# A change to a kernel

A Trainium2 kernel in raw Bass. Each change is traced through the code before it is run; then its result is given, and at the end why.

## The inputs

From the reference program:

~~~python
D_MODEL = 1024
BATCH = 1
SEQ = 256
DEPTH = 2
HEAD_DIM = 64
ROPE_THETA = 10000.0
EPS = 1e-6
Q_BLOCK = 128
A_HEADS = 4
MOBA_BLOCK = 256
MOBA_TOPK = 3
B_HEADS = 8
B_KV_HEADS = 2
WINDOW = 128
C_HEADS = 4
C_HALF = HEAD_DIM // 2
N_BRANCH = 3
D_FF = 2816
CONV_W = 3
A_W = A_HEADS * HEAD_DIM
B_QW = B_HEADS * HEAD_DIM
B_KVW = B_KV_HEADS * HEAD_DIM
C_W = C_HEADS * HEAD_DIM
IN_SIZES = (A_W, A_W, A_W, B_QW, B_KVW, B_KVW, C_W, C_W, C_W, N_BRANCH * D_MODEL)
IN_COLS = sum(IN_SIZES)
SPLIT_POINTS = tuple(np.cumsum(IN_SIZES)[:-1].tolist())
RWKV_HEADS = 8
RWKV_HEAD_DIM = 64
RWKV_WIDTH = RWKV_HEADS * RWKV_HEAD_DIM
DECAY_LORA = 64
AAA_LORA = 64
GATE_LORA = 128
RWKV_GN_EPS = 64e-5
RWKV_COLS = 3 * RWKV_WIDTH + DECAY_LORA + AAA_LORA + GATE_LORA
CONF_WIDTH = 256
CONF_CONV_WIDTH = 31
CONF_COLS = 2 * CONF_WIDTH
SHORT_WIDTH = 256
SHORT_CONV_WIDTH = 3
SHORT_COLS = 3 * SHORT_WIDTH
N_BRANCHES = 3
GATE_COLS = N_BRANCHES * D_MODEL
N_EXPERTS = 8
TOP_K = 2
def setup_inputs(seed=0):
    out = dict(first_inputs(seed))
    for name, value in second_inputs(seed + 1).items():
        if name != "x":
            out[name + "_2"] = value
    return out
def setup_inputs(seed=0):
    import zlib
    import numpy as np
    out = dict(_drawn_inputs(seed))
    spreads = {}
    factors = {'qn_a': 7.883,
     'kn_a': 8.0,
     'qn_b': 8.0,
     'kn_b': 8.0,
     'sinks': 7.046,
     'qn_c': 3.396,
     'kn_c': 3.256,
     'subln': 3.274,
     'conv_b': 4.725,
     'rwkv_w2_2': 8.0,
     'rwkv_a0_2': 5.546,
     'rwkv_k_k_2': 43.535,
     'rwkv_k_a_2': 7.489,
     'rwkv_ln_g_2': 30.483,
     'rwkv_ln_b_2': 29.517,
     'conf_dw_b_2': 5.206,
     'conf_ln_g_2': 21.696,
     'conf_ln_b_2': 23.408}
    for name, (base, spread) in spreads.items():
        noise = np.random.default_rng([zlib.crc32(name.encode()), seed]).standard_normal(out[name].shape)
        drawn = base * np.exp(spread * noise) if base else spread * noise
        out[name] = __import__('jax').numpy.asarray(drawn.astype(out[name].dtype))
    for name, factor in factors.items():
        out[name] = (out[name] * factor).astype(out[name].dtype)
    return out
~~~

## The kernel

This version passes the check below. Parts that the changes do not touch are left out, as marked.

~~~python
from contextlib import ExitStack
import numpy as np
import concourse.bass as bass
from concourse import mybir
F32 = mybir.dt.float32
F32R = mybir.dt.float32r
ALU = mybir.AluOpType
ACT = mybir.ActivationFunctionType
AX = mybir.AxisListType
P = 128
SEQ = 256
TB = SEQ // P
D = 1024
KT = D // P
DEPTH = 2
FF = 2816
FJ = FF // 256
N_EXP = 8
MORE = 3
# ... lines 20 to 24 left out
ALPHA = (2.0 * DEPTH) ** 0.25
# ... lines 26 to 38 left out
FFN_0 = MIX2_0 + MIX2
MIX2_1 = FFN_0 + FFN
MOE_0 = MIX2_1 + MIX2
N_UNITS = MOE_0 + N_EXP * FFN
# ... lines 43 to 49 stand in the diff
    for j in range(FJ):
        order += [("gate", j), ("up", j)]
        if j:
            order.append(("down", j - 1))
    return order + [("down", FJ - 1)]
def moe_order():
    order = []
    for j in range(FJ):
        order += [("near", j), ("far", j)]
# ... lines 59 to 61 left out
BRANCHES = {"b1": [(c, b) for c in range(4) for b in (0, 1)] + [(c, 2) for c in range(4)],
            "b2": [(c, b) for c in range(4) for b in (1, 2)] + [(c, 0) for c in range(4)]}
FFN_UNIT = {key: n for n, key in enumerate(ffn_order())}
class Rotation:
    def __init__(self, early, late, turnover):
        self.at = [i % early if i < turnover else (i - turnover) % late for i in range(FFN)]
        assert [self.at[i] for i in range(-late, 0)] == list(range(late))
        self.uses = [self.at.count(b) for b in range(early)]
    def nth(self, i):
# ... lines 71 to 87 left out
MOE_UNIT = {key: n for n, key in enumerate(moe_order())}
class Names:
    def __init__(self):
        self.at, self.size = {}, 0
    def add(self, name, width):
        self.at[name] = (self.size, width)
# ... lines 94 to 113 left out
CST = const_names()
class Steps:
    def __init__(self, sem, known, where):
        self.sem, self.known, self.where = sem, known, where
        self.now, self.steps, self.kind, self.start = 0, {}, "once", 0
    def done(self, *key):
        key = self._named(key)
        self.now += 1
        self.steps[key] = (self.kind, self.now - self.start)
        return self.sem, 1
# ... lines 124 to 132 left out
    def of(self, *key):
        last = self._named(key)
        key = last if last in self.steps or last in self.known else key
        return self.sem, self._value(*(self.steps.get(key) or self.known.get(key, ("once", 1))))
    def before(self, *key):
        return self.sem, self._value(*self.known.get(key, ("turn", 1)), lag=1)
    def last(self):
        return self.sem, self._value(self.kind, self.now - self.start)
    def same(self, key, as_key):
        self.steps[self._named(key)] = self.steps[self._named(as_key)]
    def enter(self):
        self.kind, self.start = "turn", self.now
        self.steps["base"] = self.now
    def again(self):
        self.steps["per"] = self.now - self.start
        self.now = self.start
    def leave(self):
        self.kind, self.start = "after", self.now
# ... lines 151 to 156 stand in the diff
            return ctx.enter_context(nc.sbuf_tensor(name, [P, -(-width // 8) * 8], F32))[:, 0:width]
        where = {"turn": None, "turns": None, "last": False}
        def steps(name):
            return Steps(ctx.enter_context(nc.semaphore(name)), known.get(name, {}), where)
# ... lines 161 to 163 left out
        cst = sb("cst", CST.size)
        norm_rows = sb("norm_rows", 2 * D)
# ... lines 166 to 169 left out
        gates = sb("gates", 24 * SEQ)
# ... lines 171 to 175 left out
        Z = sb("Z", 21504)
        z_at = nc.sbuf_base - 4 * 21504
        def rounded(name, at, width, base=None):
# ... lines 179 to 200 left out
        banks = [ctx.enter_context(nc.psum_tensor(f"bank{i}", [P, 512], F32))[:, :] for i in range(8)]
# ... lines 202 to 204 left out
        def ct(name, i=0, n=None):
            a, w = CST.at[name]
            return cst[:, a + i:a + (w if n is None else i + n)]
        small_at = {}
        def sm(name, width):
            if name not in small_at:
                used = sum(w for _, w in small_at.values())
                assert used + width <= 512
                small_at[name] = (used, width)
            a, w = small_at[name]
            return small[:, a:a + w]
        s_swapped = [ctx.enter_context(nc.semaphore(f"halves_swapped{b}")) for b in range(2)]
        T = steps("matmul_done")
# ... lines 218 to 223 stand in the diff
        s_x = [ctx.enter_context(nc.semaphore(f"x{tb}_loaded")) for tb in range(TB)]
        s_norm_rows = ctx.enter_context(nc.semaphore("norm_rows_loaded"))
        s_group_rows = ctx.enter_context(nc.semaphore("group_rows_loaded"))
        s_out = ctx.enter_context(nc.semaphore("out_stored"))
# ... lines 228 to 233 stand in the diff
        def home(h):
            return ring[:, h * UNIT:(h + 1) * UNIT] if h < RING else Z[:, 13312 + (h - RING) * UNIT:13312 + (h - RING + 1) * UNIT]
        def slot(u):
# ... lines 237 to 368 left out
        xr = xres.rearrange("p (b n) -> p b n", b=TB)
        xk = xT.rearrange("p (k n) -> p k n", k=KT)
        yk = yT.rearrange("p (k n) -> p k n", k=KT)
        gk = gates.rearrange("p (k n) -> p k n", k=24)
        hid = gates[:, 0:1024].rearrange("p (b c n) -> p b c n", b=2, c=2)
        act = gates[:, 1024:2048].rearrange("p (b n) -> p b n", b=2)
        cg = gates[:, 2048:3072].rearrange("p (b c n) -> p b c n", b=2, c=2)
        cv = gates[:, 3072:4096].rearrange("p (b c n) -> p b c n", b=2, c=2)
        act_m, hid_m = (gates[:, a:a + 512].rearrange("p (b n) -> p b n", b=2) for a in (0, 512))
        y_hi, y_lo = rounded("y_hi", 1024, D, gates_at), rounded("y_lo", 1024 + D, D, gates_at)
        pick = gates[:, 3072:3328].rearrange("p (b n) -> p b n", b=TB)
# ... lines 380 to 391 stand in the diff
        wa, pg = rkv[:, 12, :], rkv[:, 13, :]
        conf = Z[:, 3584:4608].rearrange("p (t n) -> p t n", n=SEQ)
        short = Z[:, 4608:6144].rearrange("p (t n) -> p t n", n=SEQ)
        a_ = Z[:, 6144:7168].rearrange("p (t n) -> p t n", n=SEQ)
        b_ = Z[:, 7168:8192].rearrange("p (t n) -> p t n", n=SEQ)
        tm = Z[:, 8192:11264].rearrange("p (x b n) -> p x b n", x=3, b=TB)
        rwo = Z[:, 11264:12288].rearrange("p (b n) -> p b n", b=TB)
        gram = Z[:, 12288:14336].rearrange("p (h n) -> p h n", h=8)
# ... lines 400 to 423 left out
        def grow(v, shape, axis):
            return v.unsqueeze(axis).broadcast_to(shape)
        def load_turns(eng):
            eng.wait_ge(*V.of("turns"))
            where["turns"] = eng.value_load(turn_cells[0:1, 0:1], min_val=N_EXP - 1, max_val=N_EXP - 1 + MORE)
        @block.sync
        def _(sp):
            x_rows, out_rows = (d.rearrange("(b p) n -> p b n", p=P) for d in (x_d, out_d))
            sp.dma_start(xr[:, 0, :], x_rows[:, 0, :]).then_inc(s_x[0], 16)
# ... lines 433 to 436 left out
            sp.dma_start(xr[:, 1, :], x_rows[:, 1, :]).then_inc(s_x[1], 16)
            n_main = {1: LAYER1, 2: 2 * LAYER1, 3: FFN_0 + FFN, 4: MOE_0}[n_stages]
            ffn_starts = [l * LAYER1 + N_IN1 + N_PROJ + N_OUT for l in range(DEPTH)] + [FFN_0]
            def swap_halves(l, i):
                c, m = QK_PAIRS[i]
                sp.wait_ge(*pair_copied(l, i))
                if i >= 2:
                    sp.wait_ge(*G.of("roped", l, i - 2))
# ... lines 445 to 464 left out
            if n_stages == 4:
# ... lines 466 to 472 left out
                def turn(n, peeled, expert, next_expert):
                    where["turn"] = n
                    for i in range(2, FFN + 2):
                        user = MOE_SLOT.last_user(i)
                        if user >= 2:
                            sp.wait_ge(*V.of("moe_lo", user))
                        elif peeled:
                            sp.wait_ge(*(V.of("first_lo", user) if user >= 0 else first_free(i)))
                        else:
                            sp.wait_ge(*V.before("moe_lo", user % FFN))
                        if i < FFN:
                            load(i, expert)
                        else:
                            load(i - FFN, next_expert)
# ... lines 487 to 507 left out
        def _(pe):
# ... lines 509 to 571 left out
            def rows_split(j, n, key):
                last = j == FJ - 1
# ... lines 574 to 613 left out
            def project_out(l, blk, u0):
                at = 8 * BRANCHES[blk][0][1]
                steps = [(n, c, tb, half) for n in range(2) for c in range(2) for tb in range(TB) for half in range(2)]
# ... lines 617 to 992 left out
            if n_stages == 4:
# ... lines 994 to 999 left out
                mm(three[:, 2, :], ct("ones"), sel[:, 1, 0:8], start=False, stop=True).then_inc(*T.done("places"))
# ... lines 1001 to 1007 left out
                def scatter(tb, out):
                    for half in range(2):
                        for y in (y_hi, y_lo):
                            r = mm(out[half], pickT[:, tb * P:(tb + 1) * P], y[:, half * 512:(half + 1) * 512],
                                   start=(y is y_hi), stop=(y is y_lo))
                    return r
                def turn(n, peeled, last=False):
                    where["turn"] = n
                    def up(kind, j):
# ... lines 1017 to 1019 left out
                        else:
                            pe.wait_ge(*(V.of("first_lo", i) if peeled else V.before("moe_lo", i)))
# ... lines 1022 to 1026 left out
                        r.then_inc(*T.done("moe_unit", i))
                        T.same((f"moe_{kind}", j), ("moe_unit", i))
                    def turn_hidden(j):
                        pe.wait_ge(*V.of("moe_hidden", j))
                        if j:
                            pe.wait_ge(*V.of("hT", j - 1))
# ... lines 1033 to 1047 stand in the diff
                                    r = mm(banks[half], a[:, j % 2, c * P:(c + 1) * P],
                                           moe_part(b, i)[:, c * D + half * 512:c * D + (half + 1) * 512],
                                           start=(j == 0 and c == 0 and a is hT_hi and b is w_hi),
                                           stop=(j == FJ - 1 and c == 1 and b is w_lo))
                        r.then_inc(*T.done("moe_unit", i))
                        T.same(("moe_down", j), ("moe_unit", i))
                    for j in range(FJ):
                        if j == 0:
                            pe.wait_ge(*(V.of("xe0", 0) if peeled else V.before("xe", 0)))
                        elif j >= 2:
                            pe.wait_ge(*V.of("moe_hidden", j - 2))
                        up("near", j)
# ... lines 1060 to 1078 stand in the diff
                            r.then_inc(*T.done("pickT"))
                        if j == 4 and not last:
                            pe.wait_ge(*V.of("pick"))
                            for tb in range(TB):
                                r = mm(banks[7][:, 256:257], pick[:, tb, :], ct("token", tb, 1), start=(tb == 0), stop=(tb == TB - 1))
# ... lines 1084 to 1090 stand in the diff
                            if k % 4 == 3:
                                r.then_inc(*T.done("gather", k // 4))
                    turn_hidden(FJ - 1)
                    down(FJ - 2)
                    down(FJ - 1)
                T.enter()
                turn(0, True)
# ... lines 1098 to 1103 left out
                pe.wait_ge(*V.of("pickT"))
                pe.wait_ge(*V.of("last_y", 1))
                for tb in range(TB):
                    scatter(tb, banks[2 + 4 * tb:4 + 4 * tb]).then_inc(*T.done("last_scattered", tb))
        @block.scalar
        def _(sc):
# ... lines 1110 to 1117 left out
            def x_block_out(tb, k):
# ... lines 1119 to 1121 left out
                act_(xk[:, k:k + 2, at], src, ACT.Copy).then_inc(*A.done("x_block", tb, k))
            def x_hi_out(tag, l, tb, gain, dst=x_hi, ks=range(KT)):
                for k in ks:
# ... lines 1125 to 1128 left out
                    if gain:
                        act_(dst[:, k, at], src[:, k % 2, :], ACT.Copy, scale=pr(gain, k)).then_inc(*A.done("x_hi", tag, l, tb, k))
                    elif k % 2:
                        act_(dst[:, k - 1:k + 1, at], src, ACT.Copy).then_inc(*A.done("x_hi", tag, l, tb, k))
            def tokens_out(tag, l, u):
                sc.wait_ge(*T.of("unit", u))
                act_(first_tokens, banks[3], ACT.Copy).then_inc(*A.done("first_tokens", tag, l))
            def out_split(o0, n, free):
# ... lines 1137 to 1139 left out
                act_(out_hi[n], slot(o0 + n), ACT.Copy).then_inc(*A.done("hi", o0 + n))
            def sum_split(blk, l, n):
                sc.wait_ge(*V.of("merged", blk, l, 8 + n))
                at = 8 * BRANCHES[blk][0][1] + 2 * n
                act_(sum_hi[:, 2 * n:2 * n + 2, :], gk[:, at:at + 2, :], ACT.Copy).then_inc(*A.done("sum_hi", blk, l, n))
            def ffn_split(f0, n):
# ... lines 1146 to 1148 left out
                act_(part(w_hi, n), slot(f0 + n), ACT.Copy).then_inc(*A.done("hi", f0 + n))
# ... lines 1150 to 1159 left out
            def rms_sum(tag, l, tb, half, ready):
# ... lines 1161 to 1164 left out
                if half:
                    sc.wait_ge(*A.last())
# ... lines 1167 to 1338 left out
            def mixer(l, u0):
# ... lines 1340 to 1411 left out
                for p in range(TB):
# ... lines 1413 to 1432 left out
                    for cc in range(2):
# ... lines 1434 to 1436 left out
                        act_(xs[ch, :], banks[0][ch, :], ACT.Copy).then_inc(*A.done("xs", l, c))
                        fill(sum(CHUNK_FILL[:2]))
                        sc.wait_ge(*T.of("o", l, c))
                        act_(rwo[ch, p, :], banks[2][ch, :], ACT.Copy).then_inc(*A.done("o", l, c))
# ... lines 1441 to 1472 left out
            if n_stages == 4:
                mixer(1, MIX2_1)
                for i in range(2):
                    sc.wait_ge(*moe_loaded(i, 0))
                    act_(moe_part(w_hi, i), moe_slot(i), ACT.Copy).then_inc(*A.done("first_hi", i))
# ... lines 1478 to 1481 left out
                for i in range(2):
                    sc.wait_ge(*T.of("gather0", i))
                    act_(flat(xe_hi[:, 4 * i:4 * i + 4, :]), banks[2 + i], ACT.Copy).then_inc(*A.done("xe0", i))
                def y_high(half, key):
                    act_(y_hi[:, half * 512:(half + 1) * 512], banks[half], ACT.Copy, scale=sm("slot_weight", 1)).then_inc(*key)
                def turn(n, peeled, last=False):
                    where["turn"] = n
                    order = moe_order()
                    def hT(j):
                        sc.wait_ge(*T.of("turned_hidden", j))
                        if j >= 2:
                            sc.wait_ge(*T.of("moe_down", j - 2))
                        elif not peeled:
# ... lines 1495 to 1506 stand in the diff
                            sc.wait_ge(*(moe_loaded(i, n) if i < FFN else moe_loaded(i - FFN, n + 1)))
                            user = MOE_PART.last_user(i)
                            if user >= 0:
                                sc.wait_ge(*T.of("moe_unit", user))
                            elif not peeled:
                                sc.wait_ge(*T.before("moe_unit", user % FFN))
                            act_(moe_part(w_hi, at), moe_slot(at), ACT.Copy).then_inc(*A.done("moe_hi", at))
                        kind, j = order[i - 2]
                        if kind == "far":
                            sc.wait_ge(*T.of("moe_far", j))
                            if j >= 2:
                                sc.wait_ge(*V.of("moe_hidden", j - 2))
                            elif not peeled:
                                sc.wait_ge(*V.before("moe_hidden", FJ - 1))
# ... lines 1521 to 1529 stand in the diff
                            for x in range(0 if last else 2):
                                sc.wait_ge(*T.of("gather", x))
                                act_(flat(xe_hi[:, 4 * x:4 * x + 4, :]), banks[2 + x], ACT.Copy).then_inc(*A.done("xe", x))
                            hT(FJ - 1)
                A.enter()
                turn(0, True)
                A.again()
                load_turns(sc)
                with sc.Fori(1, where["turns"]) as n:
                    turn(n, False)
# ... lines 1540 to 1546 stand in the diff
                    layer_norm_sum("ln2", 1, tb)
        @block.vector
        def _(ve):
            where["last"] = False
            v = nc.vector
            def own():
                ve.wait_ge(*V.last())
# ... lines 1554 to 1619 left out
            def rms_apply(tag, l, tb):
                ve.wait_ge(*G.of("rstd", tag, l, tb))
# ... lines 1622 to 1654 left out
            def merge(blk, l, ns=range(12)):
                first = BRANCHES[blk][0][1]
# ... lines 1657 to 1925 left out
            def mixer(l, u0):
# ... lines 1927 to 1980 left out
                v.tensor_tensor(flat(a_), flat(kk), flat(t2), ALU.mult).then_inc(*V.done("at", l))
# ... lines 1982 to 2025 left out
                before = Filler(lambda n, q: None, lambda n: None)
# ... lines 2027 to 2178 left out
            if n_stages == 4:
# ... lines 2180 to 2188 left out
                sel, place, wgt = (every[:, 2 * i:2 * i + 2, :] for i in range(3))
# ... lines 2190 to 2195 left out
                v.tensor_reduce(sm("negtop", 2), lv, AX.X, ALU.max, negate=True).then_inc(*V.done("negtop"))
                fs, es = (grow(lv, [P, TB, 8, 8], axis) for axis in (2, 3))
                tie = grow(ct("tie").rearrange("p (e f) -> p e f", e=8), [P, TB, 8, 8], 1)
                v.tensor_tensor(eq_, fs, es, ALU.is_equal).then_inc(*V.done("eq"))
                v.tensor_tensor(gt_, fs, es, ALU.is_gt).then_inc(*V.done("gt"))
# ... lines 2201 to 2203 left out
                v.tensor_tensor(gt_, gt_, eq_, ALU.add).then_inc(*V.done("rank"))
                own()
                v.tensor_reduce(sm("rank", 16).rearrange("p (b e) -> p b e", b=TB), gt_, AX.X, ALU.add).then_inc(*V.done("rank"))
                own()
                rk = sm("rank", 16).rearrange("p (b e) -> p b e", b=TB)
                v.tensor_scalar(sel[:, :, 0:8], rk, 1.5, None, ALU.is_lt).then_inc(*V.done("selected"))
# ... lines 2210 to 2214 left out
                v.tensor_reduce(sm("wsum", 2), wv, AX.X, ALU.add).then_inc(*V.done("wsum"))
# ... lines 2216 to 2221 left out
                v.tensor_copy(place[:, :, 0:8], banks[1][:, 0:16].rearrange("p (b e) -> p b e", b=TB))\
                    .then_inc(*V.done("place"))
                v.tensor_scalar(sm("full", 8), banks[1][:, 16:24], P + 0.5, None, ALU.is_gt).then_inc(*V.done("full"))
                own()
                def one_hot(dst, n, times, key):
                    for tb in range(TB):
                        which = tables[:, 0:48] if times == "sel" else tables[:, 96:144]
                        at = bass.ds(n + 24 * tb, 1)
                        v.tensor_scalar(dst[:, tb, :], ct("slots"), tables[:, 48:96][:, at], which[:, at],
                                        ALU.is_equal, ALU.mult).then_inc(*V.done(key))
                ve.wait_ge(*V.of("place"))
# ... lines 2233 to 2239 left out
                v.tensor_tensor_scan(sm("nth", 8), ct("ones", 0, 8), sm("full", 8), 0.0, ALU.mult, ALU.add)\
                    .then_inc(*V.done("nth"))
                own()
                v.tensor_scalar(turn_cells[:, 0:1], sm("nth", 8)[0:1, 7:8], float(N_EXP - 1), None, ALU.add)\
                    .then_inc(*V.done("cells"))
                v.tensor_scalar(turn_cells[:, 1 + MORE:2 + MORE], sm("nth", 8)[0:1, 7:8], 0.0, None, ALU.mult)\
# ... lines 2246 to 2249 left out
                for q in range(MORE):
                    v.scalar_tensor_tensor(out=mine[:, q, :], in0=sm("nth", 8), scalar=q + 1.0, in1=sm("full", 8),
                                           op0=ALU.is_equal, op1=ALU.mult).then_inc(*V.done("mine"))
                own()
                v.tensor_tensor(which, mine, grow(ct("slots", 0, 8), [P, MORE, 8], 1), ALU.mult).then_inc(*V.done("which"))
# ... lines 2255 to 2258 left out
                v.tensor_reduce(sm("whom", MORE), which, AX.X, ALU.add).then_inc(*V.done("whom"))
# ... lines 2260 to 2263 left out
                v.tensor_copy(turn_cells[:, 1:1 + MORE], sm("whom", MORE)[0:1, :]).then_inc(*V.done("cells"))
                v.tensor_scalar(place[:, :, 8:8 + MORE], place[:, :, 8:8 + MORE], -float(P), None, ALU.add)\
                    .then_inc(*V.done("cells"))
                V.same(("turns",), ("cells",))
                xe_low("xe0", "xe0")
                def y_low(half, key):
# ... lines 2270 to 2299 stand in the diff
                                .then_inc(*V.done("moe_lo", at))
                        kind, j = order[i - 2]
                        if kind == "far":
# ... lines 2303 to 2305 left out
                            elif not peeled:
                                ve.wait_ge(*T.before("turned_hidden", FJ - 1))
                            v.tensor_tensor(hid_m[:, j % 2, :], act_m[:, j % 2, :], banks[4 + j % 2][:, 256:512], ALU.mult)\
# ... lines 2309 to 2319 stand in the diff
                                one_hot(pick, n + 1, "sel", "pick")
# ... lines 2321 to 2329 stand in the diff
                                xe_low("xe", "xe")
                            hT(FJ - 1)
                V.enter()
                turn(0, True)
                V.again()
                load_turns(ve)
                with ve.Fori(1, where["turns"]) as n:
                    turn(n, False)
# ... lines 2338 to 2344 stand in the diff
                    y_low(half, V.done("last_y", half))
                own()
                def add_last(tb, half, total):
                    d = xr[:, tb, half * 512:(half + 1) * 512]
# ... lines 2349 to 2351 left out
            V.steps[("final",)] = (V.kind, V.now - V.start)
        @block.gpsimd
        def _(po):
            where["last"] = False
            g = nc.gpsimd
            def own():
                po.wait_ge(*G.last())
# ... lines 2359 to 2361 left out
            def rms(tag, l):
                for tb in range(TB):
                    po.wait_ge(*V.of("rms", tag, l, tb))
                    power(sm("rstd", 2)[:, tb:tb + 1], sm("ms", 2)[:, tb:tb + 1], G.done("rstd", tag, l, tb))
            def block1(l):
                rms("b1", l)
                def roped(i):
# ... lines 2369 to 2371 left out
                    po.wait_ge(*halves_swapped(l, i))
                    g.tensor_tensor(halves(q), halves(q), grow(ct("cos" + dim), [P, m, SEQ], 1), ALU.mult).then_inc(*G.done("cosq", l, i))
                    own()
                    po.wait_ge(*V.of("rotsin", l, i))
                    g.tensor_tensor(q, q, rot[:, i % 2, 0:w], ALU.add).then_inc(*G.done("roped", l, i))
# ... lines 2377 to 2382 left out
            def ln(tag, l, key):
                for tb in range(TB):
                    po.wait_ge(*V.of("lnvar", tag, l, tb))
                    power(sm("rstd", 2)[:, tb:tb + 1], sm("ms", 2)[:, tb:tb + 1], G.done("lnrstd", tag, l, tb))
                po.wait_ge(*V.of(key, l, TB - 1))
# ... lines 2388 to 2391 left out
            def load_group_rows(l):
                g.dma_start(group_rows, rows_d[l, 4 * D:4 * D + 1024].partition_broadcast(P)).then_inc(s_group_rows, 16)
            def mixer(l, u0):
                def group_rstd(tb):
                    po.wait_ge(*V.of("gms", l, tb))
                    var = sm("gvar", 16)[:, 8 * tb:8 * tb + 8]
                    power(var, var, G.done("grstd", l, tb))
                def masked(p, lv, gg):
                    hs = slice(4 * gg, 4 * gg + 4)
                    g.tensor_tensor(off[:, hs, :], gram[:, hs, BA], grow(ct("levels", lv * 64, 64), [P, 4, 64], 1), ALU.mult)\
                        .then_inc(*G.done("off", l, p, lv, gg))
                if l == 0:
                    po.wait_ge(s_par, 32)
                    po.wait_ge(s_const, 32)
                po.wait_ge(*V.of("cum", l))
                g.tensor_tensor(flat(t2), flat(t1), flat(t0), ALU.subtract).then_inc(*G.done("cumex", l))
                for p in range(TB):
                    for gg in range(2):
                        hs = slice(4 * gg, 4 * gg + 4)
                        po.wait_ge(*V.of("first", l, p, gg))
                        po.wait_ge(*V.of("gram", l, p, 1, gg))
                        if p:
                            po.wait_ge(*T.of("o", l, 1))
                        else:
                            po.wait_ge(*V.of("bonus", l))
                            po.wait_ge(*V.of("ends", l))
                        ident4 = grow(ct("unit"), [P, 4, 64], 1)
                        g.tensor_tensor(tri[:, hs, :], tri[:, hs, :], ident4, ALU.add).then_inc(*G.done("tri1", l, p, gg))
                        masked(p, 0, gg)
                        inv = invs[0]
                        g.tensor_tensor(inv[:, hs, :], gram[:, hs, BA], grow(ct("near"), [P, 4, 64], 1), ALU.mult)\
                            .then_inc(*G.done("inv1", l, p, gg))
                        own()
                        g.tensor_tensor(inv[:, hs, :], inv[:, hs, :], ident4, ALU.add).then_inc(*G.done("first", l, p, gg))
                    for lv in range(5):
                        for gg in range(2):
                            if lv:
                                po.wait_ge(*T.of("lev", l, p, lv - 1, gg))
# ... lines 2430 to 2435 left out
            g.memset(mh, -0.5).then_inc(*G.done("minus_half"))
# ... lines 2437 to 2439 left out
            if n_stages >= 3:
                mixer(0, MIX2_0)
                po.wait_ge(*V.of("gb", 0))
                load_group_rows(1)
                ln("ln2", 0, "x2")
            if n_stages == 4:
                load_norm_rows(1, 0)
                mixer(1, MIX2_1)
# ... lines 2448 to 2467 stand in the diff
    i, j = np.meshgrid(np.arange(P), np.arange(P), indexing="ij")
    c["ident"] = (i == j).astype(f)
    c["ones64"] = (i // 64 == j // 64).astype(f)
    c["ones32"] = (i // 32 == j // 32).astype(f)
    c["mean256"] = np.full((P, P), 1.0 / 256, f)
    for dim in (64, 32):
        half = dim // 2
        sign = np.where(np.arange(P) % 2 == 0, -1.0, 1.0).astype(f)[:, None]
# ... lines 2476 to 2520 left out
    at = [0]
# ... lines 2522 to 2593 left out
~~~

## The check

Each version is built for the chip and then run in the instruction-level simulator with its race detector on. The run must end, and the outputs must be finite and agree with the reference within bounds. A version can fail by a data race, a semaphore race, a deadlock, NaN or inf, wrong values, a read of memory that it has not written, or a refusal by the build. The simulator fills memory that was never written with NaN and refuses most reads of bytes that still belong to an earlier tile. The race detector takes semaphore waits and drains, with what follows from them, as order. Queue order serves between TensorE's matmuls and transposes, except in the row-tile case below; on another engine it does not order a compute instruction's write after an earlier compute instruction's read, whatever the distance. It also counts as data races, when nothing orders them, two engines on one PSUM bank and 32-partition quadrant, reads included; two matmuls from different row tiles of one tiling mode into one bank and quadrant; and two Pool instructions in which different Q7 cores both read or both write the same 16 partitions, the cores being counted from each operand's start partition. A wait on an engine's compute instruction covers its earlier compute instructions. Most reads of SBUF or PSUM bytes last written under another tensor's name are refused, padding included.

## Change 1, to the kernel above

~~~diff
--- before.py
+++ after.py
@@ -43,7 +43,6 @@
 RING = 4
 MOE_RING, MOE_RING_LATE, MOE_TURNOVER = 6, 5, 18
 MOE_SPLIT, MOE_SPLIT_LATE, MOE_SPLIT_TURNOVER = 4, 3, 24
-SCATTER = (3, 5)
 SPLIT = 3
 def ffn_order():
     order = []
@@ -151,6 +150,7 @@
         self.where["turn"], self.where["last"] = self.where["turns"], True
 def emit(nc, known, stream, par_d, cst_d, rows_d, x_d, out_d, n_stages):
     turn_rows_d = nc.dram_tensor("turn_rows", (SEQ, D), F32).ap()
+    slot_rows_d = nc.dram_tensor("slot_rows", (1 + N_EXP + MORE, P, D), F32).ap()
     ctx = ExitStack()
     with ctx:
         def sb(name, width):
@@ -218,6 +218,7 @@
         A = steps("scalar_done")
         V = steps("vector_done")
         G = steps("pool_done")
+        L = steps("last_turn_rows_found")
         s_head = ctx.enter_context(nc.semaphore("head_loaded"))
         s_const = ctx.enter_context(nc.semaphore("const_loaded"))
         s_par = ctx.enter_context(nc.semaphore("par_loaded"))
@@ -228,6 +229,8 @@
         s_rows_kept = ctx.enter_context(nc.semaphore("rows_kept"))
         s_rows_asked = ctx.enter_context(nc.semaphore("rows_asked"))
         s_gathered = ctx.enter_context(nc.semaphore("rows_gathered"))
+        s_slots_kept = ctx.enter_context(nc.semaphore("slot_rows_kept"))
+        s_slots_back = [ctx.enter_context(nc.semaphore(f"slot_rows_back{tb}")) for tb in range(TB)]
         s_slot = [ctx.enter_context(nc.semaphore(f"slot{i}_loaded")) for i in range(RING + 2)]
         s_moe_slot = [ctx.enter_context(nc.semaphore(f"moe_slot{i}_loaded")) for i in range(MOE_RING)]
         block = ctx.enter_context(nc.Block())
@@ -380,12 +383,19 @@
         pickw = gates[:, 3328:3584].rearrange("p (b n) -> p b n", b=TB)
         pickT = rounded("pickT", 3584, TB * P, gates_at)
         pickw_sum = gates[:, 3840:4096]
-        moe_acc = gates[:, 4096:6144].rearrange("p (b n) -> p b n", b=TB)
+        y_rows = gates[:, 4096:4096 + D]
+        slot_tables = {"slot_row": (0, 16), "slot_over": (16, 16), "slot_hot": (32, 16), "slot_first": (48, 8), "slot_more": (56, 8),
+                       "slot_end": (64, 1), "slot_kept": (72, 2 * TB), "slot_at": (80, 2 * TB), "slot_share": (88, 2 * TB)}
+        def slot_table(name):
+            a, w = slot_tables[name]
+            return gates[:, 3072 + a:3072 + a + w]
+        slot_rows = [[gates[:, 5120:5120 + D], Z[:, 12288:12288 + D]], [gates[:, a:a + D] for a in (1024, 1024 + D)]]
         xe_hi, xe_lo = (rounded(n, a, KT * P).rearrange("p (k n) -> p k n", k=KT)
                         for n, a in (("xe_hi", 13440), ("xe_lo", 14464)))
         hT_hi, hT_lo = (rounded(n, a, 512).rearrange("p (b n) -> p b n", b=2) for n, a in (("hT_hi", 15488), ("hT_lo", 16000)))
         turn_rows = Z[:, 12288:12288 + D]
-        row_at = ctx.enter_context(nc.sbuf_tensor("row_at", [P, 8], mybir.dt.uint32))[:, 0:1]
+        row_at_and_back = ctx.enter_context(nc.sbuf_tensor("row_at", [P, 8], mybir.dt.uint32))
+        row_at, rows_back_at = row_at_and_back[:, 0:1], row_at_and_back[:, 1:1 + 2 * TB]
         turn_cells = ctx.enter_context(nc.sbuf_tensor("turn_cells", [1, 2 + MORE], mybir.dt.int32))[:, :]
         rkv = Z[:, 0:3584].rearrange("p (t n) -> p t n", n=SEQ)
         r_, k_, v_ = rkv[:, 0:4, :], rkv[:, 4:8, :], rkv[:, 8:12, :]
@@ -1033,15 +1043,13 @@
                         for c in range(2):
                             r = nc.tensor.transpose(banks[6][:, c * P:(c + 1) * P], hid_m[:, j % 2, c * P:(c + 1) * P],
                                                     ct("ident"))
-                            if c == 0 and peeled and j in SCATTER:
-                                r.then_inc(*T.done("scattered", SCATTER.index(j)))
                         r.then_inc(*T.done("turned_hidden", j))
                     def down(j):
                         i = MOE_UNIT[("down", j)]
                         pe.wait_ge(*V.of("moe_lo", i))
                         pe.wait_ge(*V.of("hT", j))
                         if j == 0:
-                            pe.wait_ge(*V.of("y", 1))
+                            pe.wait_ge(*A.of("y", 1))
                         for c in range(2):
                             for half in range(2):
                                 for a, b in ((hT_hi, w_hi), (hT_lo, w_hi), (hT_hi, w_lo)):
@@ -1060,19 +1068,11 @@
                         if j == 0:
                             pe.wait_ge(*(V.of("xe0", 1) if peeled else V.before("xe", 1)))
                         up("far", j)
-                        if j - 1 in SCATTER and not peeled:
-                            tb = SCATTER.index(j - 1)
-                            pe.wait_ge(*(V.of("acc", 0) if tb else V.before("pickT")))
-                            if tb == 0:
-                                pe.wait_ge(*V.of("y", 1))
-                            scatter(tb, banks[2:4]).then_inc(*T.done("scattered", tb))
                         if j:
                             turn_hidden(j - 1)
                         if j >= 2:
                             down(j - 2)
-                        if j == 8:
-                            if not last:
-                                pe.wait_ge(*V.of("row_at"))
+                        if j == 8 and last:
                             pe.wait_ge(*V.of("pickw"))
                             for tb in range(TB):
                                 r = nc.tensor.transpose(banks[7][:, tb * P:(tb + 1) * P], pickw[:, tb, :], ct("ident"))
@@ -1084,7 +1084,6 @@
                             r.then_inc(*T.done("row_at"))
                     if not last:
                         pe.wait_ge(s_gathered, n * 16 + 16)
-                        pe.wait_ge(*V.of("acc", 1))
                         for k in range(KT):
                             r = nc.tensor.transpose(banks[2 + k // 4][:, (k % 4) * P:(k % 4 + 1) * P],
                                                     turn_rows[:, k * P:(k + 1) * P], ct("ident"))
@@ -1495,12 +1494,12 @@
                             sc.wait_ge(*T.before("moe_down", FJ - 1))
                         act_(hT_hi[:, j % 2, :], banks[6][:, 0:256], ACT.Copy).then_inc(*A.done("hT", j))
                     for half in range(2):
+                        at = slice(half * 512, (half + 1) * 512)
                         if peeled:
-                            act_(y_hi[:, half:half + 1], ct("ones", 0, 1), ACT.Copy).then_inc(*A.done("y", half))
+                            act_(y_rows[:, half:half + 1], ct("ones", 0, 1), ACT.Copy).then_inc(*A.done("y", half))
                         else:
-                            sc.wait_ge(*T.before("scattered", 1))
                             sc.wait_ge(*T.before("moe_down", FJ - 1))
-                            y_high(half, A.done("y", half))
+                            act_(y_rows[:, at], banks[half], ACT.Copy).then_inc(*A.done("y", half))
                     for i in range(2, FFN + 2):
                         at = i % FFN
                         if i < FFN or not last:
@@ -1521,9 +1520,8 @@
                             act_(act_m[:, j % 2, :], banks[4 + j % 2][:, 0:256], ACT.Silu).then_inc(*A.done("moe_silu", j))
                             if j:
                                 hT(j - 1)
-                            if j == 9:
+                            if j == 9 and last:
                                 sc.wait_ge(*T.of("pickT"))
-                                sc.wait_ge(*V.of("y", 1))
                                 act_(pickw_sum, banks[7][:, 0:256], ACT.Copy, accum_out=sm("slot_weight", 1))\
                                     .then_inc(*A.done("slot_weight"))
                         if (kind, j) == ("down", FJ - 3):
@@ -1540,7 +1538,7 @@
                 A.leave()
                 turn(where["turns"], False, True)
                 sc.wait_ge(*T.of("moe_down", FJ - 1))
-                sc.wait_ge(*T.of("scattered", 1))
+                sc.wait_ge(*V.of("slots_added", 1))
                 for half in range(2):
                     y_high(half, A.done("last_y", half))
                 for tb in range(TB):
@@ -2270,30 +2268,60 @@
                     at = slice(half * 512, (half + 1) * 512)
                     v.scalar_tensor_tensor(out=y_lo[:, at], in0=banks[half], scalar=sm("slot_weight", 1),
                                            in1=y_hi[:, at].bitcast(F32), op0=ALU.mult, op1=ALU.subtract).then_inc(*key)
+                def find_slot_rows():
+                    row, over, hot = (slot_table(n).rearrange("p (b e) -> p b e", b=TB) for n in ("slot_row", "slot_over", "slot_hot"))
+                    rank = sm("rank", 16).rearrange("p (b e) -> p b e", b=TB)
+                    experts = ct("slots", 0, 8)
+                    v.tensor_scalar(slot_table("slot_first"), experts, float(P), float(P), ALU.mult, ALU.add).then_inc(*L.done("slot_first"))
+                    v.tensor_scalar(slot_table("slot_more"), experts, -float(P), float(P * (N_EXP - 2)), ALU.mult, ALU.add)\
+                        .then_inc(*L.done("slot_more"))
+                    v.tensor_scalar(over, place[:, :, 0:8], P - 0.5, None, ALU.is_gt).then_inc(*L.done("slot_over"))
+                    v.tensor_scalar(slot_table("slot_end"), sm("nth", 8)[:, 7:8], float(P), P * N_EXP - 0.5, ALU.mult, ALU.add)\
+                        .then_inc(*L.done("slot_end"))
+                    ve.wait_ge(*L.last())
+                    v.scalar_tensor_tensor(out=slot_table("slot_more"), in0=sm("nth", 8), scalar=float(P), in1=slot_table("slot_more"),
+                                           op0=ALU.mult, op1=ALU.add).then_inc(*L.done("slot_more"))
+                    v.tensor_tensor(row, place[:, :, 0:8], grow(slot_table("slot_first"), [P, TB, 8], 1), ALU.add).then_inc(*L.done("slot_row"))
+                    ve.wait_ge(*L.last())
+                    v.tensor_tensor(over, over, grow(slot_table("slot_more"), [P, TB, 8], 1), ALU.mult).then_inc(*L.done("slot_over"))
+                    ve.wait_ge(*L.last())
+                    v.tensor_tensor(row, row, over, ALU.add).then_inc(*L.done("slot_row"))
+                    ve.wait_ge(*L.last())
+                    for k in range(2):
+                        for name, of in (("slot_at", row), ("slot_share", wgt[:, :, 0:8])):
+                            v.scalar_tensor_tensor(out=hot, in0=rank, scalar=float(k), in1=of, op0=ALU.is_equal, op1=ALU.mult)\
+                                .then_inc(*L.done("slot_hot"))
+                            ve.wait_ge(*L.last())
+                            v.tensor_reduce(slot_table(name)[:, TB * k:TB * k + TB], hot, AX.X, ALU.add).then_inc(*L.done(name))
+                            ve.wait_ge(*L.last())
+                    v.tensor_scalar(slot_table("slot_kept"), slot_table("slot_at"), slot_table("slot_end"), None, ALU.is_lt)\
+                        .then_inc(*L.done("slot_kept"))
+                    ve.wait_ge(*L.last())
+                    v.tensor_tensor(slot_table("slot_share"), slot_table("slot_share"), slot_table("slot_kept"), ALU.mult)\
+                        .then_inc(*L.done("slot_share"))
+                    v.scalar_tensor_tensor(out=slot_table("slot_at"), in0=slot_table("slot_at"), scalar=-float(P),
+                                           in1=slot_table("slot_kept"), op0=ALU.add, op1=ALU.mult).then_inc(*L.done("slot_at"))
+                    ve.wait_ge(*L.last())
+                    v.tensor_scalar(rows_back_at, slot_table("slot_at"), float(P), None, ALU.add).then_inc(*L.done("rows_back_at"))
+                def add_slot_rows(tb):
+                    first, second = slot_rows[tb]
+                    share = slot_table("slot_share")
+                    ve.wait_ge(s_slots_back[tb], 32)
+                    ve.wait_ge(*L.of("rows_back_at"))
+                    v.tensor_scalar(first, first, share[:, tb:tb + 1], None, ALU.mult).then_inc(*V.done("slots_scaled", tb))
+                    own()
+                    v.scalar_tensor_tensor(out=first, in0=second, scalar=share[:, TB + tb:TB + tb + 1], in1=first,
+                                           op0=ALU.mult, op1=ALU.add).then_inc(*V.done("slots_added", tb))
+                    own()
                 def turn(n, peeled, last=False):
                     where["turn"] = n
                     order = moe_order()
-                    def accumulate(tb):
-                        ve.wait_ge(*T.of("scattered", tb))
-                        for half in range(2):
-                            d = moe_acc[:, tb, half * 512:(half + 1) * 512]
-                            if peeled:
-                                v.memset(d, 0.0).then_inc(*V.done("acc", tb))
-                            else:
-                                v.tensor_tensor(d, d, banks[2 + half], ALU.add).then_inc(*V.done("acc", tb))
                     def hT(j):
                         ve.wait_ge(*A.of("hT", j))
                         v.tensor_tensor(hT_lo[:, j % 2, :], banks[6][:, 0:256], hT_hi[:, j % 2, :].bitcast(F32), ALU.subtract)\
                             .then_inc(*V.done("hT", j))
                     for i in range(2, FFN + 2):
                         at = i % FFN
-                        if i == 4:
-                            for half in range(2):
-                                ve.wait_ge(*A.of("y", half))
-                                if peeled:
-                                    v.tensor_copy(y_lo[:, half:half + 1], ct("ones", 0, 1)).then_inc(*V.done("y", half))
-                                else:
-                                    y_low(half, V.done("y", half))
                         if i < FFN or not last:
                             ve.wait_ge(*A.of("moe_hi", at))
                             v.tensor_tensor(moe_part(w_lo, at), moe_slot(at), moe_part(w_hi, at).bitcast(F32), ALU.subtract)\
@@ -2309,11 +2337,9 @@
                                 .then_inc(*V.done("moe_hidden", j))
                         if kind == "far" and j:
                             hT(j - 1)
-                            if j - 1 in SCATTER:
-                                accumulate(SCATTER.index(j - 1))
-                            if j == 7:
-                                if not peeled:
-                                    ve.wait_ge(*T.before("pickT"))
+                            if j == 1 and last:
+                                find_slot_rows()
+                            if j == 7 and last:
                                 one_hot(pickw, n, "wgt", "pickw")
                             if j == 2 and not last:
                                 ve.wait_ge(*(T.of("gather0", 1) if peeled else T.before("gather", 1)))
@@ -2321,9 +2347,8 @@
                             if j == 5 and not last:
                                 ve.wait_ge(*T.of("row_at"))
                                 v.tensor_copy(row_at, banks[7][:, 256:257]).then_inc(*V.done("row_at"))
-                            if j == 9:
+                            if j == 9 and last:
                                 ve.wait_ge(*A.of("slot_weight"))
-                                ve.wait_ge(*T.of("scattered", 1))
                                 v.tensor_scalar(pickT, banks[7][:, 0:256], 0.0, None, ALU.is_gt).then_inc(*V.done("pickT"))
                         if (kind, j) == ("down", FJ - 3):
                             if not last:
@@ -2338,7 +2363,8 @@
                 V.leave()
                 turn(where["turns"], False, True)
                 for tb in range(TB):
-                    v.scalar_tensor_tensor(out=xr[:, tb, :], in0=xr[:, tb, :], scalar=ALPHA, in1=moe_acc[:, tb, :],
+                    add_slot_rows(tb)
+                    v.scalar_tensor_tensor(out=xr[:, tb, :], in0=xr[:, tb, :], scalar=ALPHA, in1=slot_rows[tb][0],
                                            op0=ALU.mult, op1=ALU.add).then_inc(*V.done("res2", 1, tb))
                 for half in range(2):
                     ve.wait_ge(*A.of("last_y", half))
@@ -2448,20 +2474,38 @@
                 for tb in range(TB):
                     g.dma_start(turn_rows_d[tb * P:(tb + 1) * P, :], xr[:, tb, :]).then_inc(s_rows_kept, 16)
                 po.wait_ge(s_rows_kept, 16 * TB)
-                def turn(n):
-                    where["turn"] = n
+                def keep_slot_rows(n):
+                    po.wait_ge(*A.of("y", 1))
+                    g.dma_start(slot_rows_d[n], y_rows).then_inc(s_slots_kept, 16)
+                def gather_turn(n):
                     po.wait_ge(*V.of("row_at"))
                     g.sem_inc(s_rows_asked, 1)
                     g.indirect_dma_start(turn_rows, None, turn_rows_d, bass.IndirectOffsetOnAxis(ap=row_at, axis=0))\
                         .then_inc(s_gathered, 16)
-                turn(0)
+                where["turn"] = 0
+                gather_turn(0)
                 load_turns(po)
                 with po.Fori(1, where["turns"]) as n:
-                    turn(n)
+                    where["turn"] = n
+                    keep_slot_rows(n)
+                    po.wait_ge(s_slots_kept, n * 16)
+                    gather_turn(n)
                 where["turn"], where["last"] = where["turns"], True
+                keep_slot_rows(where["turns"])
+                po.wait_ge(s_slots_kept, where["turns"] * 16)
+                po.wait_ge(*L.of("rows_back_at"))
+                po.wait_ge(*T.before("gather", 1))
+                po.wait_ge(*T.of("moe_unit", MOE_UNIT[("far", 7)]))
+                g.sem_inc(s_rows_asked, 1)
+                slots_d = slot_rows_d.rearrange("t p n -> (t p) n")
+                for tb in range(TB):
+                    for k in range(2):
+                        at = rows_back_at[:, TB * k + tb:TB * k + tb + 1]
+                        g.indirect_dma_start(slot_rows[tb][k], None, slots_d, bass.IndirectOffsetOnAxis(ap=at, axis=0))\
+                            .then_inc(s_slots_back[tb], 16)
                 ln("ln2", 1, "x2")
             G.steps[("final",)] = (G.kind, G.now - G.start)
-    return {"matmul_done": T.steps, "scalar_done": A.steps, "vector_done": V.steps, "pool_done": G.steps}
+    return {"matmul_done": T.steps, "scalar_done": A.steps, "vector_done": V.steps, "pool_done": G.steps, "last_turn_rows_found": L.steps}
 def constants():
     f = np.float32
     c = {}
~~~

### Trace

1. The diff, hunk by hunk.
 - `SCATTER` goes.
 - DRAM `slot_rows_d`, 12 blocks of 128x1024, is added.
 - Step counter `L` is added.
 - `s_slots_kept` and two `s_slots_back` are added.
 - `moe_acc` (gates 4096:6144) becomes `y_rows` (gates 4096:5120). `slot_tables` take gates 3072:3160. `slot_rows` take gates 5120:6144, Z 12288:13312, gates 1024:2048 and gates 2048:3072. `rows_back_at` takes columns 1:5 of the `row_at` tensor.
 - PE: in-turn scatters go; `down(0)` waits on `A.of("y", 1)`; pickw transposes run only in the last turn; `V.of("acc", 1)` goes before gather.
 - Scalar: banks 0 and 1 are copied unscaled into `y_rows`; slot_weight is last-turn only; the tail waits on `V.of("slots_added", 1)`.
 - Vector: `find_slot_rows`, `add_slot_rows`; `accumulate` and in-turn `y_low` go; `res2` reads `slot_rows[tb][0]`.
 - Pool: `keep_slot_rows` stores each turn; four indirect gathers at the end.
 - The returned dict gains `L`.

2. Do the row numbers point at the right blocks? Turn n copies turn n-1's banks into `y_rows`, and Pool stores block n. So expert e (turn e) lies in block e+1. `slot_first` = 128e+128, so row = place+128(e+1). For an over-full expert, `slot_more` = -128e+768+128*nth, giving place+896+128*nth. With place = 128+q and nth = 1 this is 128*9+q, and turn 8 is stored in block 9. The numbers agree.

3. Which rows count as kept? `slot_end` = 128*nth_total+1023.5. With nth_total = 0, turns is 7, blocks 1 to 7 are stored, and rows up to 1023 are kept. Block 8 would be the last turn's own output, which `last_scattered` adds. Unkept rows become (at-128)*0+128 = 128, block 1, which is written. Block 0 is never written and never addressed. The largest stored block is turns = 10, inside 12.

4. Can ACT overwrite `y_rows` while the store still reads it? The store of turn n increments `s_slots_kept`. Pool runs `po.wait_ge(s_slots_kept, n * 16)` (n=1: 16; n=6: 96) before `gather_turn(n)`. PE waits on `s_gathered` at n*16+16, transposes, then runs `down(FJ-1)`. ACT in turn n+1 waits on `T.before("moe_down", FJ - 1)` before its write. The DMA's full count is therefore in the chain, and the reuse is ordered. In turn 0 only two columns are written and nothing is stored from them.

5. Banks 0 and 1: does accumulation restart before the copy is done? `down(0)` waits on `A.of("y", 1)`, the second of the two ACT copies, which covers the first. Vector no longer reads these banks inside a turn. At turn 0, Vector's earlier reads of bank 1 come before its `moe_lo` and `hT` increments, which `down(0)` also awaits.

6. Banks 2 and 3 without the `acc` wait: the scatters that shared them are gone. Gather n+1 follows `V.before("xe", 1)` (turn 0: `xe0`), waited for at j=0. Bank 7 column 256 without the `row_at` wait at j=8: Pool issues the gather after `V.of("row_at")` and PE then waits for `s_gathered`, so the next write is ordered. In the last turn the pickw transposes into bank 7 follow the same chain from the turn before.

7. `find_slot_rows` runs at j=1 of the last turn. Its writes at gates 3072:3160 reuse `pick`, last read by PE at j=4 of the preceding turn, well before that turn's gather and last downs. Each dependent operation has `ve.wait_ge(*L.last())`. The operands are SBUF fp32, with uint32 as an output cast as for `row_at`. Pool reads `rows_back_at` after `L.of("rows_back_at")`. `_named` and `_value` are in left-out lines; no fault shows from the printed ones.

8. The gathered rows' destinations: Z 12288:13312 is `turn_rows`, whose last PE reads are covered by `T.before("gather", 1)`. Gates 5120:6144 has no printed MoE user. Gates 1024:3072 is free until the tail now that in-turn `y_hi` and `y_lo` writes are gone. Each `s_slots_back[tb]` receives two DMAs and is awaited at 32, the full count of both. The loads are ordered before `add_slot_rows`.

9. What do gates 1024:2048 hold at the tail? `slot_rows[1][0]` is `gates[:, 1024:2048]`. `y_hi` is `rounded("y_hi", 1024, D, gates_at)`, the same 4096 bytes per partition under another name. Vector at tb=1: `slots_scaled`, `own()`, then `slots_added` 1 writes `first`, `own()`, and only then `v.scalar_tensor_tensor(out=xr[:, tb, :], ..., in1=slot_rows[tb][0], ...)` with done `("res2", 1, 1)`. That `res2` reads all 1024 columns of gates 1024:2048 after the `slots_added` increment.

10. Does ACT wait for that read? Its tail is `sc.wait_ge(*T.of("moe_down", FJ - 1))`, `sc.wait_ge(*V.of("slots_added", 1))`, then directly `y_high(half, ...)`, writing `y_hi` columns 0:512 and 512:1024. The wait is met at the increment before `res2` 1. The PE wait is on matmuls that do not depend on `res2`. Vector's closing `own()` holds only Vector. The Trainium skill's overview states that the engines run in parallel and synchronise only through semaphores, so nothing orders ACT's write of gates 1024:1536 (then 1536:2048) after Vector's read of them.

11. Could `y_lo` close it? `y_low` runs on Vector after `A.of("last_y", half)`, hence after ACT's write, and gives ACT nothing. With tb=0 there is no clash, since `slot_rows[0][0]` is at 5120. The overlap is confined to tb=1, where ACT and `res2` are released by the same completion.

12. Weighing: row arithmetic, store reuse and bank reuse close. The unordered pair is `res2` 1 reading gates 1024:2048 against `y_high` writing `y_hi`. It is missing on every schedule, whichever engine is quicker. If ACT is quick, wrong values or a refused foreign-name read could also follow, but the expected first report is a data race on those bytes.

Verdict before the run: it fails with a data race (chance of passing: 5 in 100).

### Result

The version read memory that it had not written, or went out of bounds.

~~~text
RuntimeError: Attempt to read data for sbuf tensor gates (id: 13) accessed memory that's potentially conflicting with
  - y_hi_70 (line 179, 
~~~

## Trying a fix

Steps 9 and 10 found it: the refused read of `gates` is likely `res2` 1 over columns 1024:2048, and `y_hi_70` names the bytes `y_high` wrote first. The message is cut after "line 179". The ACT tail must wait for `res2` 1, under a key later reuse cannot move.

~~~diff
--- before.py
+++ after.py
@@ -1539,5 +1539,5 @@
                 turn(where["turns"], False, True)
                 sc.wait_ge(*T.of("moe_down", FJ - 1))
-                sc.wait_ge(*V.of("slots_added", 1))
+                sc.wait_ge(*V.of("slot_rows_read"))
                 for half in range(2):
                     y_high(half, A.done("last_y", half))
@@ -2367,4 +2367,5 @@
                     v.scalar_tensor_tensor(out=xr[:, tb, :], in0=xr[:, tb, :], scalar=ALPHA, in1=slot_rows[tb][0],
                                            op0=ALU.mult, op1=ALU.add).then_inc(*V.done("res2", 1, tb))
+                V.same(("slot_rows_read",), ("res2", 1, 1))
                 for half in range(2):
                     ve.wait_ge(*A.of("last_y", half))
~~~

ACT now writes `y_hi` only after `res2` 1 has completed, so its read of gates 1024:2048 precedes the write. `res2` needs nothing from the ACT tail, so no cycle arises. The alias is taken before `add_last`, whose left-out key may repeat `res2`, and adds no increment. The remaining risks are the left-out key handling and a second fault that the refused read hid; both look smaller than the chance of passing. Chance of passing: 82 in 100.

The patched version passed the check.

The run confirms that making ScalarE wait for `res2` 1 lets the version pass; a chip run was not made. It is a cure, since the write now follows the read of the shared columns. It gives up the overlap of `y_high` with that instruction. That `add_last` may repeat the `res2` key was a guess at left-out lines.

## Why change 1 failed

The rule that decides the case is the check's own: most reads of SBUF or PSUM bytes last written under another tensor's name are refused, and this one was. Before the change `res2` read `moe_acc` at gates 4096:6144, apart from `y_hi`, so ScalarE needed no wait for it.

A chip would be exposed too, not run: the Trainium skill's overview says engines run in parallel and only semaphores order them, so `res2` could add scaled expert output in place of the weighted sum of the gathered rows.

The trace in hindsight. Steps 9 and 10 found the pair and the wait that fails to separate it. Step 12 went wrong on the report: "the expected first report is a data race on those bytes". It ranked the foreign-name read as something that could "also follow" without weighing it against the check's rule that such a read is refused. Step 9 had already established two names for one range, and steps 10 and 11 that one increment releases both engines, so a refusal at the read was as much in view as a race report. That ScalarE's write would come first was not certain from the code, but step 12 did not compare the two orders.

Steps 1 and 7 give the slot tables' range as gates 3072:3160. `slot_share` starts at 88 and is 4 wide, so the tables reach 3164. The slip changes nothing, since `pick` runs to 3328.

The deciding recounts in steps 2, 3 and 8 hold: rows 128(e+1), at most 10 stored blocks, and 32 for each `s_slots_back`. Step 3 looked only at the rows addressed, not at whether a gather over `slots_d`, which includes unwritten blocks, could be objected to as a whole. The patched version keeps those gathers and passes, so the check does not object to them.

To carry over. When a change places a new buffer over bytes that a tail step writes under another name, that write must be ordered after the buffer's last reader; a wait for its last producer is not enough. If the write can land first, the simulator may refuse the read by name rather than report a race.
